# A change to a kernel

A Trainium2 kernel in raw Bass. Each change is traced through the code before it is run; then its result is given, and at the end why.

## The inputs

From the reference program:

~~~python
D_MODEL = 1024
BATCH = 1
SEQ = 512
DEPTH = 2
HEAD_DIM = 64
D_MIX = D_MODEL
N_META = 16
BLOCK = 128
PAD = BLOCK - N_META
ROPE_THETA = 500000.0
ROPE_DIM = HEAD_DIM // 4
NEG = -1e30
DSA_HEADS = 4
IDX_HEADS = 4
IDX_DIM = 64
TOPK_MAX = 256
FOX_HEADS = 4
GLA_HEADS = 4
GLA_DK = 64
GLA_DV = 128
GLA_RANK = 16
GLA_TAU = 16.0
GLA_CHUNK = 64
D_FF = ((8 * D_MODEL + 3 * 256 - 1) // (3 * 256)) * 256
IN_SPLITS = (
    DSA_HEADS * HEAD_DIM, HEAD_DIM, HEAD_DIM,
    IDX_HEADS * IDX_DIM, IDX_HEADS, IDX_DIM,
    FOX_HEADS * HEAD_DIM, FOX_HEADS * HEAD_DIM, FOX_HEADS * HEAD_DIM, FOX_HEADS,
    GLA_HEADS * GLA_DK, GLA_HEADS * GLA_DK, GLA_HEADS * GLA_DV, GLA_HEADS * GLA_DV, GLA_RANK,
)
N_IN = sum(IN_SPLITS)
kernel_name = 'hybrid_dsa_fox_gla_block'
_drawn_inputs = setup_inputs
def setup_inputs(seed: int = 0) -> dict:
    key = jax.random.key(seed)
    ks = jax.random.split(key, 16)
    f32 = jnp.float32
    def normal(k, shape, scale):
        return jax.random.normal(k, shape, f32) * scale
    def gain(k, shape):
        return 1.0 + 0.02 * jax.random.normal(k, shape, f32)
    return {
        'x': normal(ks[0], (BATCH, SEQ, D_MODEL), 1.0),
        'meta_tokens': normal(ks[1], (N_META, D_MODEL), 1.0),
        'attn_norm': gain(ks[2], (DEPTH, D_MODEL)),
        'w_in': normal(ks[3], (DEPTH, D_MODEL, N_IN), D_MODEL ** -0.5),
        'dsa_q_norm': gain(ks[4], (DEPTH, HEAD_DIM)),
        'dsa_k_norm': gain(ks[5], (DEPTH, HEAD_DIM)),
        'fox_q_norm': gain(ks[6], (DEPTH, HEAD_DIM)),
        'fox_k_norm': gain(ks[7], (DEPTH, HEAD_DIM)),
        'fox_f_bias': 2.0 + normal(ks[8], (DEPTH, FOX_HEADS), 0.1),
        'gla_gate_w2': normal(ks[9], (DEPTH, GLA_RANK, GLA_HEADS * GLA_DK), GLA_RANK ** -0.5),
        'gla_gate_b': normal(ks[10], (DEPTH, GLA_HEADS * GLA_DK), 0.1),
        'gla_out_norm': gain(ks[11], (DEPTH, GLA_DV)),
        'w_out': normal(ks[12], (DEPTH, D_MIX, D_MODEL), D_MIX ** -0.5),
        'ffn_norm': gain(ks[13], (DEPTH, D_MODEL)),
        'w_gate_up': normal(ks[14], (DEPTH, D_MODEL, 2 * D_FF), D_MODEL ** -0.5),
        'w_down': normal(ks[15], (DEPTH, D_FF, D_MODEL), D_FF ** -0.5),
    }
def setup_inputs(seed=0):
    import zlib
    import numpy as np
    out = dict(_drawn_inputs(seed))
    spreads = {}
    factors = {'dsa_q_norm': 8.0,
     'dsa_k_norm': 8.0,
     'fox_q_norm': 8.0,
     'fox_k_norm': 8.0,
     'gla_out_norm': 4.125}
    for name, (base, spread) in spreads.items():
        noise = np.random.default_rng([zlib.crc32(name.encode()), seed]).standard_normal(out[name].shape)
        drawn = base * np.exp(spread * noise) if base else spread * noise
        out[name] = jnp.asarray(drawn.astype(out[name].dtype))
    for name, factor in factors.items():
        out[name] = (out[name] * factor).astype(out[name].dtype)
    return out
~~~

## The kernel

This version passes the check below. Parts that the changes do not touch are left out, as marked.

~~~python
from contextlib import ExitStack
import numpy as np
import concourse.bass as bass
from concourse import mybir
F32 = mybir.dt.float32
F32R = mybir.dt.float32r
BF16 = mybir.dt.bfloat16
I32 = mybir.dt.int32
ALU = mybir.AluOpType
# ... lines 10 to 18 stand in the diff
TOPK = 128
EPS = 1e-6
NEG, TAKEN = -1e30, -3e38
RANK = 16
TAU = 16.0
DQ, DKIK, IQ, SMALL, FQ, FK, FV, GQ, GK, GV, GG = 0, 2, 3, 5, 6, 8, 10, 12, 14, 16, 20
N_PROJ, N_OUT, N_GU, N_DN = 24, KT, 2 * MF, 3 * KT
UNITS = N_PROJ + N_OUT + N_GU + N_DN
U_OUT, U_GU, U_DN = N_PROJ, N_PROJ + N_OUT, N_PROJ + N_OUT + N_GU
# ... lines 28 to 30 left out
N_PAR = P_W2 + 256
C_ID, C_ONE, C_BLK, C_ROT, C_COS, C_SIN = 0, 128, 256, 384, 512, 512 + N
# ... lines 33 to 37 left out
N_CST = C_EPS + 1
TOPK_ROUNDS = 1
STATS = 24
RING = 4
PLACES = (IQ, IQ + 1, SMALL, FV, GV, GV + 1, GV + 2, GV + 3, DQ, DQ + 1, FQ, FQ + 1, GG, GG + 1, GG + 2, GG + 3,
# ... lines 43 to 49 stand in the diff
class Ring:
    def __init__(self):
# ... lines 52 to 56 left out
        before = {}
# ... lines 58 to 63 left out
        at, width, before = self.next_place(job)
# ... lines 65 to 173 left out
def plan():
# ... lines 175 to 202 left out
    steps, end, taken, backs, free, ring = [], {}, {}, {}, {"PE": 0.0, "ACT": 0.0, "DVE": 0.0}, Ring()
# ... lines 204 to 217 left out
    while any(chains.values()):
# ... lines 219 to 240 left out
        place = ring.take(step) if step[0] in AUX_KINDS else None
# ... lines 242 to 258 left out
STEPS, _ = plan()
# ... lines 260 to 273 left out
def hybrid_block(nc, hT, weights, params, consts, out):
    with ExitStack() as ctx:
        def sb(name, shape, dt=F32, scope=ctx):
            return scope.enter_context(nc.sbuf_tensor(name, shape, dt))
        def sem(name):
            return ctx.enter_context(nc.semaphore(name))
# ... lines 280 to 285 left out
        cst = sb("cst", [128, N_CST])
        par_all = sb("par_all", [128, DEPTH, N_PAR])
# ... lines 288 to 292 left out
        with ExitStack() as mixers:
            def mb(name, shape, dt=F32):
                return sb(name, shape, dt, mixers)
            with ExitStack() as split_output:
                mix_hi = sb("mix_hi", [128, KT, N], F32R, split_output)
                mix_lo = sb("mix_lo", [128, KT, N], F32R, split_output)
            feat = mb("feat", [128, N_PROJ, N])
            kk = mb("kk", [128, 2, N])
            tok_small = mb("tok_small", [BLK, NB, 128])
            v_fox = mb("v_fox", [BLK, NB, 256])
            v_gla = mb("v_gla", [BLK, NB, 512])
            k_gla = mb("k_gla", [BLK, NB, 256])
# ... lines 305 to 311 left out
            probs_t = mb("probs_t", [BLK, 2, NB, BLK])
# ... lines 313 to 318 left out
            coef = mb("coef", [128, 2, NB])
        with ExitStack() as ffn:
            hhi = sb("hhi", [128, MF, N], F32R, ffn)
            hlo = sb("hlo", [128, MF, N], F32R, ffn)
# ... lines 323 to 329 stand in the diff
        hi_done = sem("hi_done")
        split_done = sem("split_done")
# ... lines 332 to 334 left out
        stored = sem("stored")
# ... lines 336 to 343 left out
        feat_ready = sem("feat_ready")
# ... lines 345 to 359 left out
        selected = sem("selected")
        max_ready = sem("max_ready")
        values_done = sem("values_done")
        heads_ready = sem("heads_ready")
        mixed_hi = sem("mixed_hi")
        state_ready = sem("state_ready")
        sigmoid_ready = sem("sigmoid_ready")
        silu_done = sem("silu_done")
        gla_mixed = sem("gla_mixed")
        gla_hi = sem("gla_hi")
        gla_split = sem("gla_split")
# ... lines 371 to 380 left out
        def cols(base, n, rows=slice(0, 128)):
            return cst[rows, base:base + n]
        def bank(b, n, rows=slice(0, 128)):
            return ps[rows, b * 512:b * 512 + n]
        def two_banks(b):
            return ps[:, b * 512:(b + 2) * 512].rearrange("p (a c) -> p a c", a=2)[:, :, 0:HALF]
        def halves(ap):
            return ap.rearrange("p (a c) -> p a c", a=2)
        def group_waits():
            last = {}
            for s in BACKS:
# ... lines 392 to 397 stand in the diff
            return slice(64 * (hd % 2), 64 * (hd % 2) + 64)
        def place(k):
            return PLACES.index(k)
        def pair(k):
            return slice(place(k), place(k) + 2)
# ... lines 403 to 405 left out
        def fox_gate():
            return feat[fox_rows, place(SMALL)]
        block = ctx.enter_context(nc.Block())
        @block.sync
        def _(sp):
            for k in range(0, KT, 2):
                sp.dma_start(h[:, k], hT[k * 128:(k + 1) * 128, :]).then_inc(h_loaded[k], 16)
            with sp.Fori(0, DEPTH) as l:
                with sp.Fori(0, UNITS // 2) as j:
                    for b in range(2):
                        sp.wait_ge(split_done, l * UNITS + j * 2 + (b + 1))
                        sp.dma_start(raw[:, b].rearrange("p k n -> p (k n)"),
# ... lines 418 to 424 stand in the diff
            pool.sem_inc(split_done, 2)
            with pool.Fori(0, DEPTH) as l:
                with pool.Fori(0, UNITS // 2) as j:
                    for b in range(2):
                        pool.wait_ge(hi_done, l * UNITS + j * 2 + (b + 1))
                        nc.gpsimd.tensor_tensor(wlo[:, b], raw[:, b], whi[:, b].bitcast(F32),
                                                ALU.subtract).then_inc(split_done, 1)
        @block.tensor
        def _(pe):
            pe.sem_inc(half_done, 4)
            with pe.Fori(0, DEPTH) as l:
                unit0 = pe.snap(l * UNITS + 2)
                ident, ones = cols(C_ID, 128), cols(C_ONE, 128)
# ... lines 438 to 445 left out
                def unit_half(b, bank_no, hf, x, order=range(KT), first=True, last=True, waits={}):
                    for n, k in enumerate(order):
                        for w in waits.get(k, ()):
# ... lines 449 to 470 left out
                def proj(k, hf):
# ... lines 472 to 474 left out
                    if q >= 3:
                        pe.wait_ge(feat_ready, q - 2)
                    unit_half(k % 2, q % 3, hf, x_tiles,
                              waits={n: [(x_ready, n + 1)] for n in range(KT)} if q == 0 else {})
                def norm(k):
                    b0, done = job_begin(("norm", k))
                    pe.wait_ge(sq_ready, SQUARES[k] + 1)
                    lhs = cols(C_BLK, 128) if k < GV else ones
                    for hf in range(2):
                        ins = nc.tensor.matmul(bank(b0 + hf, HALF), lhs,
                                               sqb[:, SQUARES[k] % 2, hf * HALF:(hf + 1) * HALF], start=True, stop=True)
                    ins.then_inc(done, 1)
                def rope(k):
# ... lines 488 to 490 left out
                    pe.wait_ge(feat_ready, 2 * k + 2)
                    for hf in range(2):
                        ins = nc.tensor.matmul(bank(b0 + hf, HALF), cols(C_ROT, 128),
                                               feat[:, place(k), hf * HALF:(hf + 1) * HALF], start=True, stop=True)
                    ins.then_inc(done, 1)
                def turn_tile(k):
                    b0, done = job_begin(("turn_tile", k))
                    pe.wait_ge(feat_ready, 2 * k + 2)
                    turn_blocks(feat[:, place(k), :], b0, done)
                def turn_k(t):
                    b0, done = job_begin(("turn_k", t))
                    pe.wait_ge(decayed, 2)
# ... lines 503 to 509 stand in the diff
                    b0, done = job_begin(("gate", t))
                    pe.wait_ge(feat_ready, 2 * SMALL + 2)
                    rows = slice(ROW_LR, ROW_LR + RANK)
                    for hf in range(2):
                        ins = nc.tensor.matmul(bank(b0 + hf, HALF), par[rows, P_W2 + t * 128:P_W2 + (t + 1) * 128],
                                               feat[rows, place(SMALL), hf * HALF:(hf + 1) * HALF], start=True, stop=True)
# ... lines 516 to 518 left out
                def index(i, hd):
# ... lines 520 to 524 left out
                    for a, z in pieces((i + 1) * BLK):
                        ins = nc.tensor.matmul(ps[0:BLK, b0 * 512 + a:b0 * 512 + z], feat[r, place(IQ + hd // 2), block_of(i)],
                                               kk[r, 1, a:z], start=True, stop=True)
                    ins.then_inc(done, 1)
                def logits(g, i, hd):
# ... lines 530 to 532 left out
                    if g == 0:
                        q, key = feat[r, place(DQ + hd // 2), block_of(i)], kk[r, 0, :]
# ... lines 535 to 539 left out
                    else:
                        q, key = feat[r, place(FQ + hd // 2), block_of(i)], feat[r, place(FK + hd // 2), :]
# ... lines 542 to 544 left out
                    for a, z in pieces(n):
                        o = ps[0:BLK, b0 * 512 + a:b0 * 512 + z]
# ... lines 547 to 553 left out
                        else:
                            lo = max(a, i * BLK)
                            if z > lo:
                                ins = nc.tensor.matmul(ps[0:BLK, b0 * 512 + lo:b0 * 512 + z], ident16[:],
                                                       causal16[:, lo - i * BLK:z - i * BLK], start=False, stop=True)
                    ins.then_inc(done, 1)
                def turn(g, i, hd):
                    b0, done = job_begin(("turn", g, i, hd))
# ... lines 562 to 568 stand in the diff
                def values(g, i, hd):
                    wait_taken(("turn", g, i, hd))
# ... lines 571 to 576 left out
                    for j in range(i + 1):
                        v = tok_small[:, j, 0:64] if g == 0 else v_fox[:, j, hd * 64:(hd + 1) * 64]
                        ins = nc.tensor.matmul(ps[0:BLK, 3 * 512 + hd * 64:3 * 512 + (hd + 1) * 64],
                                               probs_t[:, u % 2, j, :], v, start=(j == 0), stop=(j == i))
                    ins.then_inc(values_done, 1)
                def back(g, i):
                    b0, done = job_begin(("back", g, i))
                    pe.wait_ge(heads_ready, GROUPS[(g, i)] + 1)
                    for t in range(2):
                        ins = nc.tensor.transpose(ps[:, b0 * 512 + t * BLK:b0 * 512 + (t + 1) * BLK],
                                                  o_tok[:, t * 128:(t + 1) * 128], cols(C_ID, BLK, slice(0, BLK)))
                    ins.then_inc(done, 1)
                def gla_place(b0, hd):
                    col = (b0 + hd % 2) * 512 + (hd // 2) * BLK
                    return ps[:, col:col + BLK]
# ... lines 592 to 600 left out
                def gla_out(c):
                    b0, done = job_begin(("gla_out", c))
                    wait_taken(("gla_att", c))
                    if c == 0:
                        for t in range(4):
                            wait_taken(("turn_tile", GV + t))
                    else:
                        pe.wait_ge(state_ready, c)
                    for hd in range(4):
                        r = head_rows(hd)
                        o = gla_place(b0, hd)
                        if c:
                            nc.tensor.matmul(o, state[r, (c - 1) % 2, hd // 2, :], feat[r, place(GQ + hd // 2), block_of(c)],
# ... lines 614 to 617 left out
                def gla_kv(c):
# ... lines 619 to 622 left out
                    for t in range(2):
                        ins = nc.tensor.matmul(ps[:, b0 * 512 + t * 256:b0 * 512 + (t + 1) * 256],
# ... lines 625 to 633 left out
                pe.wait_ge(feat_ready, 2 * N_PROJ)
                with pe.Fori(0, N_OUT // 2) as j:
                    for b in range(2):
                        pe.wait_ge(split_done, unit0 + j * 2 + (U_OUT + b + 1))
                        pe.wait_ge(acc_free, j * 2 + (b + 1))
                        for hf in range(2):
                            unit_half(b, 2 * b + hf, hf, mix_tiles, order=(4, 5, 6, 7, 0, 1, 2, 3),
                                      waits={4: [(gla_split, 4)], 0: group_waits()} if hf == 0 else {})
                def gate_up(j, b, begin=False):
                    pe.wait_ge(acc_free, j * 2 + (N_OUT + b + 1))
                    for s in range(2):
                        pe.wait_ge(split_done, unit0 + j * 4 + (U_GU + 2 * b + s + 1))
                        for hf in range(2):
                            unit_half(s, 4 * b + 2 * s + hf, hf, x_tiles,
                                      waits={n: [(x_ready, KT + n + 1)] for n in range(KT)} if begin and s == hf == 0 else {})
# ... lines 649 to 657 left out
                with pe.Fori(0, KT // 2) as j:
                    for b in range(2):
                        pe.wait_ge(acc_free, j * 2 + (N_OUT + MF + b + 1))
                        for s, kts in enumerate(DN_PARTS):
                            pe.wait_ge(split_done, unit0 + j * 6 + (U_DN + 3 * b + s + 1))
                            k0 = sum(DN_PARTS[:s])
                            for hf in range(2):
                                unit_half((3 * b + s) % 2, 2 * b + hf, hf, lambda k: (hhi[:, k], hlo[:, k]),
                                          order=range(k0, k0 + kts), first=(s == 0), last=(s == 2),
                                          waits={k0: [(hid_ready, k0 + kts)]} if hf == 0 else {})
                pe.drain().then_inc(engines_done, 1)
                pe.wait_ge(layer_open, l + 1)
        @block.scalar
# ... lines 671 to 679 stand in the diff
            for k in range(KT):
                act.wait_ge(h_loaded[k], 16)
                if k >= 2:
# ... lines 683 to 689 stand in the diff
                def round_unit(n, slot):
                    act.wait_ge(half_done, half0 + (n * 2 - 2))
                    act.wait_ge(raw_loaded[slot], raw0 + (n - slot) * 8 + 16)
                    nc.scalar.activation(whi[:, slot], raw[:, slot], ACT.Copy).then_inc(hi_done, 1)
# ... lines 694 to 701 left out
                def rsqrt_mean(job, count, dst):
                    b0, taken, n = wait_done(job)
# ... lines 704 to 710 stand in the diff
                    nc.scalar.activation(xhi[:, k], h[:, k], ACT.Copy,
                                         scale=par[:, gains + k:gains + k + 1]).then_inc(xhi_ready, 1)
                def proj(k, hf):
                    if hf == 1:
                        round_unit(k + 2, k % 2)
                def square(k):
                    n = SQUARES[k]
                    if k < GV:
                        act.wait_ge(feat_ready, 2 * k + 2)
                    else:
                        p, m = turn_of(("gla_out", NB - 1))
# ... lines 722 to 725 left out
                    nc.scalar.activation(sqb[:, n % 2], feat[:, place(k)], ACT.Square).then_inc(sq_ready, 1)
                def norm(k):
# ... lines 728 to 730 left out
                    dst = rnb[:, n % 2]
                    rsqrt_mean(("norm", k), 64 if k < GV else 128, dst)
                    nc.scalar.activation(dst, dst, ACT.Exp, scale=-0.5).then_inc(rn_ready, 1)
                def copies():
                    act.wait_ge(roped, ROPES[2] + 1)
                    nc.scalar.activation(kk[64:128, 0], kk[0:64, 0], ACT.Copy).then_inc(copied, 1)
# ... lines 737 to 745 stand in the diff
                                v_fox[:, :, (k - FV) * 128:(k - FV + 1) * 128] if k < GV else
                                v_gla[:, :, (k - GV) * 128:(k - GV + 1) * 128])
                def turn_k(t):
                    take_blocks(("turn_k", t), k_gla[:, :, t * 128:(t + 1) * 128])
                def gate(t):
                    b0, taken, _ = wait_done(("gate", t))
                    nc.scalar.activation(halves(feat[:, place(GG + 2 + t)]), two_banks(b0), ACT.Identity,
                                         bias=par[:, P_GB + t:P_GB + t + 1]).then_inc(taken, 1)
                def gate_log():
# ... lines 755 to 757 left out
                    e = feat[:, pair(GG)]
                    chain(nc.scalar.activation(e, feat[:, pair(GG + 2)], ACT.Abs))
                    chain(nc.scalar.activation(e, e, ACT.Exp, scale=-1.0))
                    nc.scalar.activation(e, e, ACT.Ln, bias=cols(C_ONE, 1)).then_inc(gate_ln, 1)
                def gate_exp():
                    act.wait_ge(decay_arg, 1)
                    nc.scalar.activation(coef[:, :, 0:NB - 1], coef[:, :, 0:NB - 1], ACT.Exp, scale=1.0 / TAU).then_inc(decay_exp, 1)
                    act.wait_ge(decay_arg, 2)
                    e, d = feat[:, pair(GG)], feat[:, pair(GG + 2)]
                    chain(nc.scalar.activation(e, d, ACT.Exp, scale=1.0 / TAU))
                    nc.scalar.activation(d, d, ACT.Exp, scale=-1.0 / TAU).then_inc(decay_exp, 1)
                def fox_log():
                    p, n = turn_of(("turn_tile", SMALL))
                    act.wait_ge(job_done[p], n)
                    act.wait_ge(feat_ready, 2 * SMALL + 2)
# ... lines 773 to 777 left out
                    nc.scalar.activation(f, f, ACT.Ln, bias=cols(C_ONE, 1, fox_rows)).then_inc(fox_ln, 1)
                def fox_parts():
                    act.wait_ge(fox_part, 1)
                    nc.scalar.activation(c16[64:68], part16(), ACT.Copy).then_inc(c16_ready, 1)
                    act.wait_ge(fox_part, 2)
                    nc.scalar.activation(c16[32:36], fox_gate(), ACT.Copy).then_inc(c16_ready, 1)
                def index(i, hd):
                    b0, taken, _ = wait_done(("index", i, hd))
# ... lines 786 to 789 left out
                    nc.scalar.activation(relu[:, n % 2, 0:nk], ps[0:BLK, b0 * 512:b0 * 512 + nk], ACT.Relu,
                                         scale=1.0 / 16).then_inc(taken, 1)
                def logits(g, i, hd):
                    b0, taken, _ = wait_done(("logits", g, i, hd))
# ... lines 794 to 800 left out
                    nc.scalar.activation(probs[:, u % 3, 0:nk], ps[0:BLK, b0 * 512:b0 * 512 + nk], ACT.Exp,
                                         bias=stat[:, 1, w:w + 1], scale=0.125,
                                         accum_out=stat[:, 2, w:w + 1]).then_inc(taken, 1)
                def turn(g, i, hd):
                    b0, taken, _ = wait_done(("turn", g, i, hd))
# ... lines 806 to 817 stand in the diff
                        ins = nc.scalar.activation(feat[:, place(GV + a):place(GV + a) + 3:2, block_of(c)], bank(b0 + a, 2 * BLK)
                                                   .rearrange("p (h t) -> p h t", h=2), ACT.Copy)
                    ins.then_inc(taken, 1)
                def silu(hd):
                    act.wait_ge(feat_ready, 2 * (GG + hd) + 2)
# ... lines 823 to 828 left out
                    chain(nc.scalar.activation(s, feat[:, place(GG + hd)], ACT.Exp, scale=-1.0))
                    chain(nc.scalar.activation(s, s, ACT.Ln, bias=cols(C_ONE, 1)))
                    nc.scalar.activation(s, s, ACT.Exp, scale=-1.0).then_inc(sigmoid_ready, 1)
                def mixed(g, i):
# ... lines 833 to 835 left out
                    nc.scalar.activation(mix_hi[:, 2 * g:2 * g + 2, block_of(i)],
                                         bank(b0, 2 * BLK).rearrange("p (t q) -> p t q", t=2), ACT.Copy).then_inc(mixed_hi, 1)
                def gla_mix(hd):
                    act.wait_ge(gla_mixed, hd + 1)
                    nc.scalar.activation(mix_hi[:, 4 + hd], feat[:, place(GG + hd)], ACT.Copy).then_inc(gla_hi, 1)
# ... lines 841 to 852 left out
                for m in range(KT):
# ... lines 854 to 858 left out
                    else:
                        wait_done(("norm", GV + 3))
                    square_of(m, m % 2).then_inc(sq_ready, 1)
                prenorm(1)
                nc.scalar.preload_act_table_set("silu_and_others")
                with act.Fori(0, MF // 2) as j:
                    for b in range(2):
                        round_unit(j * 4 + (U_GU + 2 * b + 2), 0)
                        act.wait_ge(gate_scaled, j * 2 + (b + 1))
                        nc.scalar.activation(sg[:, b], sg[:, b], ACT.Silu).then_inc(sg_ready, 1)
                        round_unit(j * 4 + (U_GU + 2 * b + 3), 1)
# ... lines 870 to 875 stand in the diff
                            if not (last and 3 * b + s >= 4):
                                round_unit(j * 6 + (U_DN + 3 * b + s + 2), (3 * b + s) % 2)
# ... lines 878 to 887 left out
        def _(dve):
            for k in range(KT):
                dve.wait_ge(sq_first, k + 1)
                if k:
                    dve.wait_ge(h_done, k)
# ... lines 893 to 899 stand in the diff
                def chain(ins):
                    own[0] += 1
                    ins.then_inc(dve_step, 1)
                    dve.wait_ge(dve_step, own[0])
                nc.vector.tensor_copy(par[:], par_all[:, bass.ds(l, 1), :].rearrange("p a n -> p (a n)")).then_inc(par_ready, 1)
# ... lines 905 to 910 left out
                def x_low(k, gains, n):
                    dve.wait_ge(xhi_ready, n + 1)
                    nc.vector.scalar_tensor_tensor(xlo[:, k], h[:, k], par[:, gains + k:gains + k + 1],
                                                   xhi[:, k].bitcast(F32), ALU.mult, ALU.subtract).then_inc(x_ready, 1)
                def proj(k, hf):
                    if (k, hf) == (0, 0):
                        dve.wait_ge(rstd_ready, 1)
                    if k == GG and hf == 0:
                        dve.wait_ge(decayed, 2)
                    dve.wait_ge(half_done, half0 + (2 * k + hf + 1))
                    cut = slice(hf * HALF, (hf + 1) * HALF)
                    nc.vector.tensor_tensor(feat[:, place(k), cut], bank((2 * k + hf) % 3, HALF), rstd[:, cut],
                                            ALU.mult).then_inc(feat_ready, 1)
# ... lines 924 to 930 stand in the diff
                        nc.vector.scalar_tensor_tensor(feat[rows, place(k)], feat[rows, place(k)], par[rows, g:g + 1], rnb[rows, n % 2],
                                                       ALU.mult, ALU.mult).then_inc(normed, 1)
                    else:
                        nc.vector.scalar_tensor_tensor(feat[:, place(k)], feat[:, place(k)], par[:, P_GO:P_GO + 1], rnb[:, n % 2],
                                                       ALU.mult, ALU.mult).then_inc(normed, 1)
                    dve.wait_ge(normed, n + 1)
                def rope(k):
                    b0, taken, n = wait_done(("rope", k))
                    dve.wait_ge(feat_ready, 2 * k + 2)
                    chain(nc.vector.tensor_tensor(xnb[:, 0], feat[:, place(k)], cols(C_COS, N), ALU.mult))
                    nc.vector.tensor_tensor(halves(xnb[:, 1]), two_banks(b0), halves(cols(C_SIN, N)), ALU.mult).then_inc(taken, 1)
                    dve.wait_ge(taken, n)
# ... lines 943 to 945 left out
                    else:
                        nc.vector.tensor_tensor(feat[:, place(k)], xnb[:, 0], xnb[:, 1], ALU.add).then_inc(roped, 1)
                    dve.wait_ge(roped, ROPES[k] + 1)
                def gate_log():
                    e, z = feat[:, pair(GG)], feat[:, pair(GG + 2)]
                    dve.wait_ge(gate_ln, 1)
                    chain(nc.vector.scalar_tensor_tensor(z, z, 0.0, e, ALU.min, ALU.subtract))
# ... lines 953 to 966 stand in the diff
                    ins.then_inc(decay_arg, 1)
                def fox_log():
                    dve.wait_ge(fox_ln, 1)
                    chain(nc.vector.scalar_tensor_tensor(xnb[fox_rows, 1], fox_gate(), 0.0, xnb[fox_rows, 0], ALU.min,
                                                         ALU.subtract))
                    nc.vector.tensor_tensor_scan(fox_gate(), cst[fox_rows, C_COS:C_COS + N], xnb[fox_rows, 1], 0.0,
# ... lines 973 to 976 left out
                    chain(nc.vector.tensor_tensor(fox_gate(), fox_gate(), c16[fox_rows], ALU.subtract))
                    nc.vector.tensor_copy(part16(), fox_gate()).then_inc(fox_part, 1)
                    dve.wait_ge(fox_part, 1)
                    nc.vector.tensor_tensor(fox_gate(), fox_gate(), part16(), ALU.subtract).then_inc(fox_part, 1)
                def decays():
                    dve.wait_ge(decay_exp, 2)
                    dve.wait_ge(feat_ready, 2 * (GK + 1) + 2)
                    nc.vector.scalar_tensor_tensor(feat[:, pair(GQ)], feat[:, pair(GQ)], 0.125, feat[:, pair(GG)],
                                                   ALU.mult, ALU.mult).then_inc(decayed, 1)
                    nc.vector.tensor_tensor(feat[:, pair(GK)], feat[:, pair(GK)], feat[:, pair(GG + 2)],
# ... lines 987 to 1020 left out
                def logits(g, i, hd):
                    b0, taken, _ = wait_done(("logits", g, i, hd))
# ... lines 1023 to 1025 left out
                    nc.vector.reduce_max(stat[:, 0, w:w + 1], ps[0:BLK, b0 * 512:b0 * 512 + nk], AX.X).then_inc(max_ready, 1)
                    dve.wait_ge(max_ready, 2 * u + 1)
                    nc.vector.tensor_scalar_mul(stat[:, 1, w:w + 1], stat[:, 0, w:w + 1], -0.125).then_inc(max_ready, 1)
                def scale(g, i):
# ... lines 1030 to 1037 left out
                    nc.vector.tensor_tensor(o_tok[:].rearrange("p (h d) -> p h d", h=4),
                                            ps[0:BLK, 3 * 512:3 * 512 + 256].rearrange("p (h d) -> p h d", h=4),
                                            stat[:, 3, w:w + 4].rearrange("p (h a) -> p h a", a=1)
                                            .broadcast_to([BLK, 4, 64]), ALU.mult).then_inc(heads_ready, 1)
                def mixed(g, i):
                    dve.wait_ge(mixed_hi, BACKS[(g, i)] + 1)
                    b0, taken, _ = wait_done(("back", g, i))
                    tiles = slice(2 * g, 2 * g + 2)
                    nc.vector.tensor_tensor(mix_lo[:, tiles, block_of(i)],
                                            bank(b0, 2 * BLK).rearrange("p (t q) -> p t q", t=2),
                                            mix_hi[:, tiles, block_of(i)].bitcast(F32), ALU.subtract).then_inc(taken, 1)
                def gla_att(c):
                    b0, taken, _ = wait_done(("gla_att", c))
                    if c >= 2:
                        wait_done(("gla_out", c - 2))
                    tri = cols(C_TRI, BLK, slice(0, BLK)).bitcast(I32).rearrange("p (a t) -> p a t", a=1).broadcast_to([BLK, 2, BLK])
# ... lines 1054 to 1056 left out
                    ins.then_inc(taken, 1)
                def gla_kv(c):
                    b0, taken, n = wait_done(("gla_kv", c))
# ... lines 1060 to 1063 left out
                    for hh in range(2):
                        r = head_rows(hh)
                        kv = ps[r, b0 * 512:(b0 + 1) * 512].rearrange("p (t e) -> p t e", t=2)[:, :, hh * 128:(hh + 1) * 128]
# ... lines 1067 to 1072 left out
                    ins.then_inc(taken, 1)
                    dve.wait_ge(taken, n)
# ... lines 1075 to 1077 left out
                def silu(hd):
                    dve.wait_ge(sigmoid_ready, hd + 1)
                    dve.wait_ge(feat_ready, 2 * (GG + hd) + 2)
                    nc.vector.tensor_tensor(feat[:, place(GG + hd)], feat[:, place(GG + hd)], xnb[:, hd % 2], ALU.mult).then_inc(silu_done, 1)
                def gla_mix(hd):
                    dve.wait_ge(silu_done, 4)
                    nc.vector.tensor_tensor(feat[:, place(GG + hd)], feat[:, place(GV + hd)], feat[:, place(GG + hd)], ALU.mult).then_inc(gla_mixed, 1)
                    dve.wait_ge(gla_mixed, hd + 1)
                    dve.wait_ge(gla_hi, hd + 1)
                    nc.vector.tensor_tensor(mix_lo[:, 4 + hd], feat[:, place(GG + hd)], mix_hi[:, 4 + hd].bitcast(F32),
# ... lines 1088 to 1094 stand in the diff
                nc.vector.memset(c16[:], 0.0).then_inc(masks_ready, 1)
                nc.vector.tensor_copy(sel16[:].rearrange("p (h q) -> p h q", h=4), cols(C_SEL, 4)
# ... lines 1097 to 1105 left out
                for m in range(KT):
                    dve.wait_ge(half_done, half0 + 2 * (U_OUT + m + 1))
                    nc.vector.tensor_tensor(halves(h[:, m]), two_banks(2 * (m % 2)), halves(h[:, m]), ALU.add).then_inc(acc_free, 1)
# ... lines 1109 to 1115 left out
                with dve.Fori(0, MF // 2) as j:
                    for b in range(2):
# ... lines 1118 to 1127 left out
                        nc.vector.tensor_tensor(hlo[:, bass.ds(j * 2 + b, 1), :].rearrange("p a t -> p (a t)"), hid[:, b],
                                                hhi[:, bass.ds(j * 2 + b, 1), :].rearrange("p a t -> p (a t)").bitcast(F32),
                                                ALU.subtract).then_inc(hid_ready, 1)
                chain(nc.vector.memset(rstd[:], 0.0))
                with dve.Fori(0, KT // 2) as j:
                    for b in range(2):
                        dve.wait_ge(half_done, half0 + j * 12 + (2 * U_DN + (b + 1) * 6))
                        hm = h[:, bass.ds(j * 2 + b, 1), :].rearrange("p a (c t) -> p (a c) t", c=2)
                        nc.vector.tensor_tensor(hm, two_banks(2 * b), hm, ALU.add).then_inc(acc_free, 1)
# ... lines 1137 to 1180 left out
def shape_constants():
# ... lines 1182 to 1187 left out
    inv = np.power(np.float32(500000.0), -np.arange(half, dtype=np.float32) * np.float32(2.0) / np.float32(16))
    ang = np.arange(N, dtype=np.float32)[None, :] * inv.astype(np.float32)[:, None]
    c[:, C_COS:C_COS + N] = 1
    for base in (0, 64):
        for j in range(half):
# ... lines 1193 to 1195 left out
            for r in (lo, hi):
                c[r, C_COS:C_COS + N] = np.cos(ang[j])
                c[r, C_SIN:C_SIN + N] = np.sin(ang[j])
    c[:, C_RST:C_RST + N] = np.arange(N) % BLK != 0
    q = np.arange(BLK)
    c[:BLK, C_CAU:C_CAU + BLK] = np.where(q[None, :] > q[:, None], NEG, 0)
# ... lines 1202 to 1207 left out
def kernel(x, meta_tokens, attn_norm, w_in, dsa_q_norm, dsa_k_norm, fox_q_norm, fox_k_norm, fox_f_bias, gla_gate_w2,
           gla_gate_b, gla_out_norm, w_out, ffn_norm, w_gate_up, w_down):
# ... lines 1210 to 1217 stand in the diff
        "consts": shape_constants(),
    }
    nc = bacc.Bacc("TRN2", target_bir_lowering=False, num_devices=1)
    args = [nc.dram_tensor(f"in_{n}", v.shape, mybir.dt.from_np(v.dtype), kind="ExternalInput").ap()
            for n, v in arrays.items()]
    out = nc.dram_tensor("out_hT", (D, SEQ), F32, kind="ExternalOutput").ap()
    hybrid_block(nc, *args, out)
    r = run_bass_kernel_spmd(nc, [{f"in_{n}": v for n, v in arrays.items()}], core_ids=[0])
    return np.ascontiguousarray(r.results[0]["out_hT"].T)[None]
~~~

## The check

Each version is built for the chip and then run in the instruction-level simulator with its race detector on. The run must end, and the outputs must be finite and agree with the reference within bounds. A version can fail by a data race, a semaphore race, a deadlock, NaN or inf, wrong values, a read of memory that it has not written, or a refusal by the build. The simulator fills memory that was never written with NaN and refuses most reads of bytes that still belong to an earlier tile.

## Change 1, to the kernel above

~~~diff
--- before.py
+++ after.py
@@ -10,9 +10,10 @@
 ACT = mybir.ActivationFunctionType
 AX = mybir.AxisListType
 DEPTH, D, SEQ, META = 2, 1024, 512, 16
-N = META + SEQ
-HALF, BLK = N // 2, 88
-NB = N // BLK
+NB = 5
+BLK = -(-(META + SEQ) // NB)
+N = -(-NB * BLK // 4) * 4
+HALF = N // 2
 KT = D // 128
 FF = 2816
 MF = FF // 128
@@ -43,7 +44,7 @@
           DKIK, FK, FK + 1, FV + 1, GQ, GQ + 1, GK, GK + 1)
 NORMED = {0: P_DQ, 1: P_DQ, 2: P_DK, 6: P_FQ, 7: P_FQ, 8: P_FK, 9: P_FK}
 ROPED = (0, 1, 2, 3, 4)
-ATTEND_ORDER = [(0, 0), (0, 1), (1, 5), (0, 2), (1, 4), (0, 3), (1, 3), (0, 4), (1, 2), (0, 5), (1, 1), (1, 0)]
+ATTEND_ORDER = [(0, 0), (1, 0), (0, 1), (1, 4), (0, 2), (1, 3), (0, 3), (1, 2), (0, 4), (1, 1)]
 AUX_KINDS = ("prenorm", "norm", "rope", "turn_tile", "gate", "index", "logits", "turn", "turn_k", "gla_att", "gla_out",
              "gla_kv", "back")
 WIDE_KINDS = ("prenorm", "norm", "rope", "turn_tile", "gate", "turn_k", "gla_att", "gla_out")
@@ -323,7 +324,8 @@
             sg = sb("sg", [128, 2, N], F32, ffn)
             hid = sb("hid", [128, 2, N], F32, ffn)
         ps = ctx.enter_context(nc.psum_tensor("ps", [128, 8 * 512], F32))
-        loaded = sem("loaded")
+        par_loaded = sem("par_loaded")
+        cst_loaded = sem("cst_loaded")
         h_loaded = [sem(f"h_loaded{k}") for k in range(KT)]
         sq_first = sem("sq_first")
         raw_loaded = [sem("raw_loaded0"), sem("raw_loaded1")]
@@ -392,6 +394,9 @@
                 p, n = turn_of(("back",) + s)
                 last[p] = max(n, last.get(p, 0))
             return [(job_taken[p], n) for p, n in last.items()]
+        def chunks(ap):
+            ap = ap[..., 0:NB * BLK]
+            return ap.rearrange("p t (c s) -> p t c s" if len(ap.shape) == 3 else "p (c s) -> p c s", s=BLK)
         def block_of(i):
             return slice(i * BLK, (i + 1) * BLK)
         def head_rows(hd):
@@ -418,7 +423,7 @@
                                      weights[l, j * 2 + b]).then_inc(raw_loaded[b], 16)
             for k in range(KT):
                 sp.wait_ge(h_done, KT * DEPTH + k + 1)
-                sp.dma_start(out[k * 128:(k + 1) * 128, :], h[:, k, META:N]).then_inc(stored, 16)
+                sp.dma_start(out[k * 128:(k + 1) * 128, :], h[:, k, META:META + SEQ]).then_inc(stored, 16)
             sp.wait_ge(stored, 16 * KT)
         @block.gpsimd
         def _(pool):
@@ -503,7 +508,7 @@
                     turn_blocks(feat[:, place(GK + t), :], b0, done)
                 def turn_blocks(src, b0, done):
                     for i in range(NB):
-                        col = (b0 + i // 3) * 512 + (i % 3) * 128
+                        col = b0 * 512 + i * 128
                         ins = nc.tensor.transpose(ps[0:BLK, col:col + 128], src[:, block_of(i)], ident)
                     ins.then_inc(done, 1)
                 def gate(t):
@@ -562,7 +567,7 @@
                     wait_taken(("logits", g, i, hd))
                     u = LOGITS[(g, i, hd)]
                     for j in range(i + 1):
-                        col = b0 * 512 + (j * BLK if i < NB - 1 else (j // 3) * 512 + (j % 3) * BLK)
+                        col = b0 * 512 + j * 128
                         ins = nc.tensor.transpose(ps[0:BLK, col:col + BLK], probs[:, u % 3, block_of(j)],
                                                   cols(C_ID, BLK, slice(0, BLK)))
                     ins.then_inc(done, 1)
@@ -671,9 +676,9 @@
         def _(act):
             for k in range(1, KT, 2):
                 act.dma_start(h[:, k], hT[k * 128:(k + 1) * 128, :]).then_inc(h_loaded[k], 16)
-            act.dma_start(par_all[:], params.rearrange("l p n -> p l n")).then_inc(loaded, 16)
-            act.wait_ge(loaded, 16)
-            act.dma_start(cst[:], consts).then_inc(loaded, 16)
+            act.dma_start(par_all[:], params.rearrange("l p n -> p l n")).then_inc(par_loaded, 16)
+            act.dma_start(cst[:], consts).then_inc(cst_loaded, 16)
+            nc.scalar.preload_act_table_set("natural_log_exp_and_others")
             eps = cols(C_EPS, 1)
             def square_of(k, slot):
                 return nc.scalar.activation(sqb[:, slot], h[:, k], ACT.Square)
@@ -683,7 +688,6 @@
                     act.wait_ge(h_done, k - 1)
                 square_of(k, k % 2).then_inc(sq_first, 1)
             with act.Fori(0, DEPTH) as l:
-                nc.scalar.preload_act_table_set("natural_log_exp_and_others")
                 half0 = act.snap(l * (2 * UNITS) + 4)
                 raw0 = act.snap(l * (8 * UNITS))
                 own = [0]
@@ -704,7 +708,7 @@
                     nc.scalar.activation(halves(dst), two_banks(b0), ACT.Ln, bias=eps, scale=1.0 / count).then_inc(taken, 1)
                     act.wait_ge(taken, n)
                 def prenorm(s):
-                    act.wait_ge(loaded, 32)
+                    act.wait_ge(cst_loaded, 16)
                     rsqrt_mean(("prenorm", s), D, rstd[:])
                     nc.scalar.activation(rstd[:], rstd[:], ACT.Exp, scale=-0.5).then_inc(rstd_ready, 1)
                 def x_high(k, gains):
@@ -737,9 +741,8 @@
                     nc.scalar.activation(kk[0:64, 1], kk[64:128, 1], ACT.Copy).then_inc(copied, 1)
                 def take_blocks(job, dst):
                     b0, taken, _ = wait_done(job)
-                    src = ps[0:BLK, b0 * 512:(b0 + 2) * 512].rearrange("p (a c) -> p a c", a=2)[:, :, 0:384]
-                    nc.scalar.activation(dst.rearrange("p (a i) c -> p a i c", a=2),
-                                         src.rearrange("p a (i c) -> p a i c", i=3), ACT.Copy).then_inc(taken, 1)
+                    nc.scalar.activation(dst, ps[0:BLK, b0 * 512:b0 * 512 + NB * 128].rearrange("p (i c) -> p i c", i=NB),
+                                         ACT.Copy).then_inc(taken, 1)
                 def turn_tile(k):
                     take_blocks(("turn_tile", k),
                                 tok_small[:] if k == SMALL else
@@ -806,12 +809,8 @@
                     u = LOGITS[(g, i, hd)]
                     if u >= 2:
                         act.wait_ge(values_done, u - 1)
-                    if i < NB - 1:
-                        nc.scalar.activation(probs_t[:, u % 2, 0:i + 1], ps[0:BLK, b0 * 512:b0 * 512 + (i + 1) * BLK]
-                                             .rearrange("p (j q) -> p j q", q=BLK), ACT.Copy).then_inc(taken, 1)
-                    else:
-                        nc.scalar.activation(probs_t[:, u % 2].rearrange("p (a j) q -> p a (j q)", a=2),
-                                             two_banks(b0)[0:BLK], ACT.Copy).then_inc(taken, 1)
+                    nc.scalar.activation(probs_t[:, u % 2, 0:i + 1], ps[0:BLK, b0 * 512:b0 * 512 + (i + 1) * 128]
+                                         .rearrange("p (j q) -> p j q", q=128)[:, :, 0:BLK], ACT.Copy).then_inc(taken, 1)
                 def gla_out(c):
                     b0, taken, _ = wait_done(("gla_out", c))
                     for a in range(2):
@@ -870,6 +869,7 @@
                         act.wait_ge(hidden, j * 2 + (b + 1))
                         nc.scalar.activation(hhi[:, bass.ds(j * 2 + b, 1), :].rearrange("p a t -> p (a t)"),
                                              hid[:, b], ACT.Copy).then_inc(hhi_ready, 1)
+                nc.scalar.preload_act_table_set("natural_log_exp_and_others")
                 def down_tiles(j, last):
                     for b in range(2):
                         for s in range(3):
@@ -893,7 +893,7 @@
                     nc.vector.tensor_tensor(rstd[:], rstd[:], sqb[:, k % 2], ALU.add).then_inc(h_done, 1)
                 else:
                     nc.vector.tensor_copy(rstd[:], sqb[:, 0]).then_inc(h_done, 1)
-            dve.wait_ge(loaded, 16)
+            dve.wait_ge(par_loaded, 16)
             with dve.Fori(0, DEPTH) as l:
                 half0 = dve.snap(l * (2 * UNITS) + 4)
                 own = [0]
@@ -924,7 +924,7 @@
                 def norm(k):
                     n = NORMS[k]
                     dve.wait_ge(rn_ready, n + 1)
-                    dve.wait_ge(feat_ready, 2 * k + 2 if k < GV else 2 * N_PROJ)
+                    dve.wait_ge(feat_ready, 2 * k + 2)
                     if k < GV:
                         rows = slice(0, 64) if k == DKIK else slice(0, 128)
                         g = NORMED[k]
@@ -953,14 +953,14 @@
                     for t in range(2):
                         chain(nc.vector.tensor_tensor_scan(feat[:, place(GG + t)], cols(C_RST, N), feat[:, place(GG + 2 + t)], 0.0,
                                                            ALU.mult, ALU.add))
-                    b = e.rearrange("p t (c s) -> p t c s", s=BLK)
+                    b = chunks(e)
                     mid, end = b[:, :, :, BLK // 2 - 1], b[:, :, :, BLK - 1]
                     chain(nc.vector.tensor_tensor(coef[:, :, 0:NB - 1], end[:, :, 0:NB - 1], mid[:, :, 0:NB - 1], ALU.subtract))
                     nc.vector.tensor_tensor(coef[:, :, 0:NB - 1], coef[:, :, 0:NB - 1], mid[:, :, 1:NB], ALU.add).then_inc(decay_arg, 1)
                     for t in range(2):
-                        centre = feat[:, place(GG + t)].rearrange("p (c s) -> p c s", s=BLK)[:, :, BLK // 2 - 1:BLK // 2]
-                        ins = nc.vector.tensor_tensor(feat[:, place(GG + 2 + t)].rearrange("p (c s) -> p c s", s=BLK),
-                                                      feat[:, place(GG + t)].rearrange("p (c s) -> p c s", s=BLK),
+                        centre = chunks(feat[:, place(GG + t)])[:, :, BLK // 2 - 1:BLK // 2]
+                        ins = nc.vector.tensor_tensor(chunks(feat[:, place(GG + 2 + t)]),
+                                                      chunks(feat[:, place(GG + t)]),
                                                       centre.broadcast_to([128, NB, BLK]), ALU.subtract)
                         if t == 0:
                             chain(ins)
@@ -1088,7 +1088,7 @@
                                             ALU.subtract).then_inc(gla_split, 1)
                 for k in range(KT):
                     x_low(k, P_ATT, k)
-                dve.wait_ge(loaded, 32)
+                dve.wait_ge(cst_loaded, 16)
                 nc.vector.tensor_copy(ident16[:], cols(C_ID, BLK, slice(0, BLK))).then_inc(masks_ready, 1)
                 nc.vector.tensor_copy(causal16[:], cols(C_CAU, BLK, slice(0, BLK))).then_inc(masks_ready, 1)
                 nc.vector.memset(att[:].rearrange("p c a h t -> p (c a h t)"), 0.0).then_inc(masks_ready, 1)
@@ -1210,8 +1210,9 @@
     import concourse.bacc as bacc
     from concourse.bass_utils import run_bass_kernel_spmd
     a = np.asarray
+    padding = np.zeros((N - META - SEQ, D), a(x).dtype)
     arrays = {
-        "hT": np.ascontiguousarray(np.concatenate([a(meta_tokens), a(x)[0]], axis=0).T),
+        "hT": np.ascontiguousarray(np.concatenate([a(meta_tokens), a(x)[0], padding], axis=0).T),
         "weights": lay_out_weights(a(w_in), a(w_out), a(w_gate_up), a(w_down)),
         "params": lay_out_params(a(attn_norm), a(ffn_norm), a(dsa_q_norm), a(dsa_k_norm), a(fox_q_norm), a(fox_k_norm),
                                  a(fox_f_bias), a(gla_gate_w2), a(gla_gate_b), a(gla_out_norm)),
~~~

### Trace

1. The diff, in order:
   - Constants: NB = 5, BLK = ceil(528/5) = 106, N = 532, HALF = 266.
   - ATTEND_ORDER has ten entries, with (1, 0) second.
   - `loaded` becomes `par_loaded` and `cst_loaded`.
   - `chunks` is new and cuts to 530 columns. The store slice becomes META:META + SEQ.
   - `turn_blocks`, `turn`, `take_blocks` and ACT `turn` put blocks 128 PSUM columns apart.
   - Two table preloads replace the one at the layer start.
   - DVE `norm` waits 2k+2 for every k.
   - The gate chunks use `chunks`. hT gets four zero columns.

2. Are both groups complete in the order? Group 0 has i = 0, 1, 2, 3, 4. Group 1 has 0, 4, 3, 2, 1. That is ten distinct pairs for NB = 5.

3. PSUM shapes.
   - `unit_half` and `proj` use HALF = 266 columns in one bank, 1064 of 2048 bytes.
   - `two_banks` takes 0:266 of each bank.
   - `gla_place` ends at 212, `bank(b0, 2 * BLK)` is 212 columns, and `values` still uses 256 of bank 3.
   - All fit their banks.

4. `turn_blocks`: i = 0 writes b0*512+0..127, i = 2 writes 256..383, i = 3 writes 384..511, and i = 4 writes 512..639. The last begins exactly in the next bank, so no transpose straddles. `turn_tile` and `turn_k` are in WIDE_KINDS. `take_blocks` reads NB*128 = 640 contiguous columns on 106 partitions as [106, 5, 128]; its destinations are [BLK, NB, 128] slices. Writer and reader agree column for column.

5. `turn`: at i = 0 one block is at 0..105. At i = 3, j = 3 ends at 384+106 = 490, in one bank. At i = 4, j = 4 is at 512..617, in the second bank. The reader takes (i+1)*128 columns and cuts each to 0:BLK, so the unwritten columns 106..127 of each slot are dropped. At i = 3 its bound is 512, exactly one bank. Is the i = 4 job given two banks? The width rule in Ring is left out. The old code had the same need at i = NB-1 (528 columns) and only there; now 4*106 = 424 fits one bank and 530 does not, so the need again falls on NB-1 alone.

6. Logits at i = 4: n = 530. Taking a cut at 512 (the body of `pieces` is left out), the mask of group 1 runs 424..512 with causal16 0:88, then 512..530 with 88:106. The partial products hit the bank their piece opened.

7. Loads. ACT starts both DMAs with separate semaphores, each reaching 16 by one DMA only. DVE waits `par_loaded` 16 before copying par, and `cst_loaded` 16 before ident16. ACT reads `eps` in `prenorm`, after its own `cst_loaded` wait. The Trainium skill's DMA page says two DMAs in flight sharing one semaphore can fill each other's count; the split avoids that after the middle wait goes. PE's first wait for cst lies in left-out lines that the diff does not alter, so it did not name `loaded`.

8. Table preloads. The first now precedes the squares. After the FFN's Silu, the natural-log set is loaded again before the down tiles, so layer 1 starts with Ln and Exp available. Copy is a filler in every set by the ScalarE skill page. The tables are right at each Exp and Ln shown.

9. DVE `norm` for GV tiles: the removed threshold was 48, the new one is 2k+2. feat_ready is incremented by DVE itself. The tile's data comes from ACT `gla_out`, then the square, PE `norm` and `rn_ready`; DVE waits `rn_ready` n+1 first. The shorter wait cannot expose that data, and it cannot add a deadlock.

10. `chunks`: [128, 2, 532] is cut to 530 and becomes [128, 2, 5, 106]; mid is index 52, end 105. The 2-D branch yields [128, 5, 106], matching the broadcast centre. Columns 530 and 531 of GG+2 keep their log gate rather than a centred sum. The whole-tile Exp reads them, but they are initialised and small.

11. Padding. hT is [1024, 532] with zeros in 528..531, so no h column is unwritten. The rstd there is (eps)^-0.5 = 1000, finite, and 0*1000 = 0. Real queries 0..527 precede all padding under the causal mask, and the scans run forward. Could a padding row produce NaN, then reach real rows as 0*NaN in layer 1? Its logits are finite and the Exp sum is positive. The selection code, lines 987 to 1020, is left out; ties at zero are its only novelty.

12. Columns 530 and 531 of mix_hi and mix_lo. `mixed` writes `block_of(i)` only, ending at 530, while the output units take both halves, up to 532 if `unit_half` slices by HALF. Is this a read of unwritten memory? `split_output` closes before `feat = mb(...)`, so the 16 mix tiles lie on feat places 0..15. Tiles 0..3 of mix_hi are IQ, IQ+1, SMALL and FV; those of mix_lo are DQ, DQ+1, FQ and FQ+1. DVE's `proj` wrote every column there, so the bytes are initialised. They are written under the name feat rather than mix_hi, so a strict owner check would object. By address they are finite, and each output column depends only on its own input column. Neither column is stored. PE has waited `feat_ready` 2*N_PROJ and later DVE results, so an order exists.

13. Does the new early (1, 0) overwrite a source under that alias? `mixed(1, 0)` writes SMALL and FV columns 0..105 and FQ and FQ+1 columns 0..105. FV blocks were turned before `values`, and after `norm` block 0 of FQ and FQ+1 is used only by `logits(1, 0)`. SMALL rows are also read by `gate`, whose position relative to back(1, 0) is set by the unseen planner. `gate` becomes ready right after SMALL, k = 5, while group 1 needs FQ, FK and FV, k = 6 to 11. The printed dependencies favour the safe order without proving it.

14. Space: NB*(128+256+512+256)*4 falls by 4608 bytes in the mixers, against 384 for feat. In the FFN, hhi and hlo grow by 704 bytes and sg and hid by 64; smaller N-wide buffers add little.

15. Matmul contractions over 106 partitions and transposes into partitions 0..105 start at partition 0, legal for PE, ACT and DVE. The store slice is 16:528, 512 columns, matching out.

16. Weighing: no printed line gives a certain fault. The riskiest new access is the read of mix columns 530 and 531, closed by the alias and `proj`'s full-width writes to `feat[:, place(k), cut]`. Ownership by name and the early (1, 0) remain as residual doubts. The forecast is a pass.

Verdict before the run: it passes the check (chance of passing: 70 in 100).

### Result

The version read memory that it had not written, or went out of bounds.

~~~text
RuntimeError: Attempt to read data for sbuf tensor mix_hi (id: 19) accessed memory that's potentially conflicting with
  - feat (line 278, 
~~~

## Trying a fix

Step 12 names the read and waves it through. In the message, `mix_hi` (id 19) is read, and line 278 goes with `feat`. Columns 530 and 531 of tiles 0 to 3 last got `feat` writes; `mixed` must fill them in `mix_hi` and `mix_lo`.

~~~diff
--- before.py
+++ after.py
@@ -833,4 +833,6 @@
                     if g:
                         act.wait_ge(c16_ready, 3)
+                    if BACKS[(g, i)] == len(BACKS) - 1:
+                        chain(nc.scalar.activation(mix_hi[:, 0:4, NB * BLK:N], h[:, 0:4, NB * BLK:N], ACT.Copy))
                     nc.scalar.activation(mix_hi[:, 2 * g:2 * g + 2, block_of(i)],
                                          bank(b0, 2 * BLK).rearrange("p (t q) -> p t q", t=2), ACT.Copy).then_inc(mixed_hi, 1)
@@ -1044,4 +1046,7 @@
                     b0, taken, _ = wait_done(("back", g, i))
                     tiles = slice(2 * g, 2 * g + 2)
+                    if BACKS[(g, i)] == len(BACKS) - 1:
+                        chain(nc.vector.tensor_tensor(mix_lo[:, 0:4, NB * BLK:N], h[:, 0:4, NB * BLK:N],
+                                                      mix_hi[:, 0:4, NB * BLK:N].bitcast(F32), ALU.subtract))
                     nc.vector.tensor_tensor(mix_lo[:, tiles, block_of(i)],
                                             bank(b0, 2 * BLK).rearrange("p (t q) -> p t q", t=2),
~~~

The last `mixed` writes both padding columns of all eight tiles from finite `h`, before the counts that `group_waits` needs. Full-width users of the aliased places should be finished by then. The `chain` calls add one step per engine and no memory. The remaining risks are the unseen reset of those steps, a late `gate` read of SMALL, and a second fault behind the early `(1, 0)`. A pass is likelier than not. Chance of passing: 77 in 100.

The patched version passed the check.

The pass bears out that the padding columns needed values written under the names of the mix tensors. The message names `mix_hi` alone; that `mix_lo` needed the same follows from the code. The pass does not show whether both `chain` waits are needed, as no hunk ran alone, and the patched version was not run on a chip. The patch cures the fault and gives up no part of the change; the values it takes from `h` only fill padding columns, which are not stored. That the chosen `mixed` is the last one rests on the left-out numbering of `BACKS`. Writing at `i == NB - 1` in each group might be another place; it would write the aliased `feat` columns earlier.

## Why change 1 failed

The check's rule decides the case: most reads of bytes that still belong to an earlier tile are refused, this matmul's too, whatever finite value they hold. Before the change `N` was `NB * BLK` = 6 × 88 = 528, so the writes through `block_of(i)` covered every column that the two halves read. Tiles 4 to 7 stay covered, because `gla_mix` writes them whole.

On a chip the stale bytes would be old `feat` values. A matmul output column depends only on its own moving column, and the store takes `META:META + SEQ`, up to 528. Padding tokens would change, but they lie causally after every real one. By the code, likely only the checker objects; not run.

The trace in hindsight. Step 12 found the place and asked the right question, then closed it with "DVE's `proj` wrote every column there, so the bytes are initialised", though it added that "a strict owner check would object". The stated check has that very rule, so that sentence was already the failure. `block_of(i)` ending at 530, against `HALF` = 266 twice, pointed to it before the run, though the slices inside `unit_half` are left out. Step 16 then called the read closed and left ownership as a residual doubt.

Step 13 raised an early (1, 0) overwriting `feat` sources. The patched version leaves the order of groups alone and passed, so no such fault shows. Step 14's figures hold: the four buffers it sums, 1152 floats per block, are 27648 bytes at NB = 6 and 23040 at 5, a fall of 4608, and the growth of `hhi` and `hlo` is 2 × 22 × 4 × 4 = 704 bytes. `probs_t` and the other mixer buffers were not summed.

To carry over. When a length is rounded up past the blocks that fill it, compare the written columns with the read columns for each tensor under its own name; where tensors alias, a write through the earlier name does not satisfy this checker for most reads.
